# A change to a kernel

A Trainium2 kernel in raw Bass. Each change is traced through the code before it is run; then its result is given, and at the end why.

## The inputs

From the reference program:

~~~python
D_MODEL = 1024
BATCH = 1
SEQ = 1024
DEPTH = 1
GRID_W = 64
CTX_LEN = 256
EPS = 1e-6
ROPE_THETA = 10000.0
Q_BLOCK = 128
BRANCH_WIDTH = D_MODEL // 2
N_BRANCH = 3
DA_HEADS = 4
DA_V_DIM = BRANCH_WIDTH // DA_HEADS
DA_QK_DIM = DA_V_DIM // 2
POOL_WINDOWS = (2, 4, 8, 16)
POOL_GROUPS = 4
POOL_GROUP = BRANCH_WIDTH // POOL_GROUPS
WA_HEAD_DIM = 64
WA_HEADS = BRANCH_WIDTH // WA_HEAD_DIM
WA_KV_HEADS = 2
WA_GROUP = WA_HEADS // WA_KV_HEADS
WA_WINDOW = 128
WA_BLOCK = 128
D_FF = ((8 * D_MODEL + 3 * 256 - 1) // (3 * 256)) * 256
IN_SPLITS = (
    DA_HEADS * 2 * DA_QK_DIM,
    DA_HEADS * 2 * DA_QK_DIM,
    DA_HEADS * DA_V_DIM,
    BRANCH_WIDTH,
    WA_HEADS * WA_HEAD_DIM,
    WA_KV_HEADS * WA_HEAD_DIM,
    WA_KV_HEADS * WA_HEAD_DIM,
    N_BRANCH * D_MODEL,
)
kernel_name = 'hybrid_diffattn_pool_swa_adaln_block'
_drawn_inputs = setup_inputs
def setup_inputs(seed: int = 0) -> dict:
    key = jax.random.key(seed)
    ks = jax.random.split(key, 17)
    def nrm(k, shape, s):
        return jax.random.normal(k, shape, jnp.float32) * s
    return {
        'x': nrm(ks[0], (BATCH, SEQ, D_MODEL), 1.0),
        'c': nrm(ks[1], (BATCH, D_MODEL), 1.0),
        'ctx': nrm(ks[2], (BATCH, CTX_LEN, D_MODEL), 1.0),
        'c_ctx': nrm(ks[3], (D_MODEL,), 1.0),
        'w_ada': nrm(ks[4], (DEPTH, D_MODEL, 6 * D_MODEL), 0.5 * D_MODEL ** -0.5),
        'b_ada': nrm(ks[5], (DEPTH, 6 * D_MODEL), 0.02),
        'norm_g': 1.0 + nrm(ks[6], (DEPTH, 4, D_MODEL), 0.02),
        'w_in': nrm(ks[7], (DEPTH, D_MODEL, IN_WIDTH), D_MODEL ** -0.5),
        'da_lambda': nrm(ks[8], (DEPTH, 4, DA_QK_DIM), 0.1),
        'da_subln_g': 1.0 + nrm(ks[9], (DEPTH, DA_V_DIM), 0.02),
        'pool_w': nrm(ks[10], (DEPTH, POOL_GROUPS, POOL_GROUP, POOL_GROUP), POOL_GROUP ** -0.5),
        'pool_scale': 1.0 + nrm(ks[11], (DEPTH, BRANCH_WIDTH), 0.02),
        'wa_sink': nrm(ks[12], (DEPTH, WA_HEADS), 0.5),
        'w_branch': nrm(ks[13], (DEPTH, N_BRANCH, BRANCH_WIDTH, D_MODEL), BRANCH_WIDTH ** -0.5),
        'w_out': nrm(ks[14], (DEPTH, D_MODEL, D_MODEL), D_MODEL ** -0.5),
        'w_ffn_in': nrm(ks[15], (DEPTH, D_MODEL, 2 * D_FF), D_MODEL ** -0.5),
        'w_ffn_out': nrm(ks[16], (DEPTH, D_FF, D_MODEL), D_FF ** -0.5),
    }
def setup_inputs(seed=0):
    import zlib
    import numpy as np
    out = dict(_drawn_inputs(seed))
    spreads = {}
    factors = {'norm_g': 4.145, 'da_lambda': 5.024, 'da_subln_g': 8.0, 'pool_scale': 8.0, 'wa_sink': 8.0}
    for name, (base, spread) in spreads.items():
        noise = np.random.default_rng([zlib.crc32(name.encode()), seed]).standard_normal(out[name].shape)
        drawn = base * np.exp(spread * noise) if base else spread * noise
        out[name] = jnp.asarray(drawn.astype(out[name].dtype))
    for name, factor in factors.items():
        out[name] = (out[name] * factor).astype(out[name].dtype)
    return out
~~~

## The kernel

This version passes the check below. Parts that the changes do not touch are left out, as marked.

~~~python
import math
from contextlib import ExitStack
import numpy as np
import concourse.bass as bass
from concourse import mybir
F32 = mybir.dt.float32
F32R = mybir.dt.float32r
BF16 = mybir.dt.bfloat16
ALU = mybir.AluOpType
ACT = mybir.ActivationFunctionType
AX = mybir.AxisListType
P = 128
D = 1024
# ... lines 14 to 18 left out
TT = TOK // P
HALF = 512
NH = SEQ // HALF
GRID_W = 64
# ... lines 23 to 28 left out
WA_KV = 2
# ... lines 30 to 70 left out
def mixer_in(nc, sem, block, banks, io, keep):
# ... lines 72 to 76 left out
    UN = [(c, k) for c in range(3) for k in range(KC)]
# ... lines 78 to 81 left out
    before = lambda kinds, p: sum(PAIRS[i] in kinds for i in range(p))
    assert [len(order[k]) for k in "gru"] == [12, 6, 2]
    with ExitStack() as ctx:
        sb = lambda n, s, d=F32: ctx.enter_context(nc.sbuf_tensor(n, s, d))
# ... lines 86 to 95 left out
        v_hi, v_lo = (over(5120 * j, n, [P, KC, 2 * VW], F32R) for j, n in enumerate(("v_hi", "v_lo")))
# ... lines 97 to 106 left out
        t1, u2 = keep["gate_row"][:, 0:HALF], keep["gate_row"][:, HALF:D]
        ctx_full = [keep["gate_row"][:, j * CTX:(j + 1) * CTX] for j in range(4)]
# ... lines 109 to 139 left out
        ss, rs = sb("ss", [P, TT]), sb("rs", [P, TT])
# ... lines 141 to 163 left out
        keep["products"] = (acc_done, NP * PRODUCTS)
# ... lines 165 to 188 left out
        def _(sp):
# ... lines 190 to 231 left out
            sp.wait_ge(turned, len(UN))
# ... lines 233 to 296 left out
        def _(pe):
            def transposes(u):
                c, k = UN[u]
# ... lines 300 to 358 left out
            for j in range(5):
                pe.wait_ge(kl_ready, j + 1)
                if j < 2:
                    pe.wait_ge(full_ready, len(UN))
# ... lines 363 to 401 left out
        def _(act):
            def square(t):
# ... lines 404 to 408 left out
                act.activation(junk, xt[c][:, j, :], ACT.Square, accum_out=ss[:, t:t + 1]).then_inc(sq_done, 1)
            def root(c):
                a, b = CH[c][0], CH[c][-1] + 1
                act.wait_ge(mean_ready, c + 1)
                act.activation(rs[:, a:b], ss[:, a:b], ACT.Sqrt).then_inc(rs_ready, 1)
            def modulate(u):
                c, k = UN[u]
# ... lines 416 to 544 left out
            def first_product(p):
                act.wait_ge(acc_done, p * PRODUCTS + 1)
                if p == 0:
                    for j in range(2):
                        act.wait_ge(lo_ready[j], len(UN) // 2)
# ... lines 550 to 615 left out
        def low_part(eng, u):
            c, k = UN[u]
# ... lines 618 to 627 left out
        def _(pool):
# ... lines 629 to 656 left out
            for u in range(17, len(UN), 2):
# ... lines 658 to 674 left out
        def _(v):
# ... lines 676 to 687 left out
            def mean(c):
                a, b = CH[c][0], CH[c][-1] + 1
                v.wait_ge(sq_done, b)
                v.tensor_scalar(ss[:, a:b], ss[:, a:b], 1.0 / D, EPS, ALU.mult, ALU.add).then_inc(mean_ready, 1)
            def normalise(c):
                a, b = CH[c][0], CH[c][-1] + 1
                v.wait_ge(rs_ready, c + 1)
                ch.link(v.reciprocal(rs[:, a:b], rs[:, a:b]))
                for t in CH[c]:
                    v.tensor_scalar(xt[c][:, t - a, :], xt[c][:, t - a, :], rs[:, t:t + 1], None, ALU.mult).then_inc(xn_ready, 1)
            def unit(u):
                c, k = UN[u]
# ... lines 700 to 714 left out
            ch.link(v.reciprocal(econd[:], econd[:]))
# ... lines 716 to 761 left out
            for u in range(16, len(UN)):
# ... lines 763 to 814 left out
            def target(p, row, half):
                if PAIRS[p] == "r":
                    v.wait_ge(rope_out[row], 32 * (before("r", p) + 1 - row))
                    return xr[row][:, half * HALF:(half + 1) * HALF]
                v.wait_ge(ost_out[row], 16 * before("gu", p))
# ... lines 820 to 822 left out
                return ost[:, 2 * row + half, :]
# ... lines 824 to 854 left out
            def late_sums(p, j, between=lambda: None):
# ... lines 856 to 865 left out
                if j:
                    for a, out in enumerate(outs):
# ... lines 868 to 870 left out
                for k in range(KC):
                    if k == 2:
                        between()
                    for a, out in enumerate(outs):
# ... lines 875 to 947 left out
def diff(nc, sem, block, banks, io, keep):
    psum, ident, neg_lam, o, ss = keep["psum"], keep["ident"], keep["neg_lam"], keep["o"], keep["o_ss"]
# ... lines 950 to 952 left out
    with ExitStack() as ctx:
        sb = lambda n, s, d=F32: ctx.enter_context(nc.sbuf_tensor(n, s, d))
# ... lines 955 to 979 left out
        products_end, last = keep["products"], keep["last_reads"]
# ... lines 981 to 984 left out
        mask = keep["gate_row"][:, 0:3 * P]
        keep["attention"] = {"cleared": (piece_used, 7), "loaded": (stage_in, 32), "products": (av_done, TILES), "late": (piece_used, PIECES), "squares": (sq_done, TILES + 1),
# ... lines 987 to 1045 left out
        def _(pool):
# ... lines 1047 to 1053 left out
            for g, w in enumerate(POOL_WINDOWS):
# ... lines 1055 to 1064 left out
                pool.sem_inc(u_used, 1)
# ... lines 1066 to 1080 left out
        def _(pe):
# ... lines 1082 to 1085 left out
            def scores(i, s):
# ... lines 1087 to 1097 left out
                for c, (c0, w) in enumerate(COLS):
# ... lines 1099 to 1102 left out
            def turn(t, i, what):
                b, bank = use(i, what)
                for n, k in enumerate(KEYS[what]):
# ... lines 1106 to 1108 left out
            def products(t, bank):
                for k in range(TT):
                    mm = pe.matmul(bank[:, 2 * P:3 * P], at[t % 2][:, k, :], val[t // TL % 2][:, k, :], start=(k == 0), stop=(k == TT - 1))
                return mm
            def step(i):
# ... lines 1114 to 1126 left out
                if t >= 1:
# ... lines 1128 to 1130 left out
                    products(t - 1, bank).then_inc(av_done, 1)
# ... lines 1132 to 1135 left out
        def _(act):
# ... lines 1137 to 1149 left out
            def copy_last(i):
# ... lines 1151 to 1166 left out
                else:
                    act.wait_ge(o_ready, t)
                    act.sem_inc(free[b], 1)
            def square(t):
                act.wait_ge(o_ready, t + 1)
                act.wait_ge(sq_done, t + 1)
                act.activation(junk[:], o[:, t:t + 1, :].rearrange("p a n -> p (a n)"), ACT.Square,
                               accum_out=ss[:, t:t + 1]).then_inc(sq_done, 1)
            act.sem_inc(sq_done, 1)
            for s in range(2):
                act.sem_inc(exp_done[s], 1)
# ... lines 1178 to 1198 left out
        def _(v):
# ... lines 1200 to 1203 left out
            def reciprocals(ch, i):
                for s in range(2):
                    v.wait_ge(exp_done[s], i + 2)
                ch.link(v.reciprocal(rec[:, i % 4, :], sums[:, i % 2, :]))
# ... lines 1208 to 1217 left out
            for b in range(2):
                v.sem_inc(free[b], 1)
            v.sem_inc(a_ready, 2)
# ... lines 1221 to 1236 left out
def window(nc, sem, block, banks, io, keep):
    psum, ident, y_hi, y_lo = keep["psum"], keep["ident"], keep["y_hi"], keep["y_lo"]
    o_da, ss, sub_g = keep["o"], keep["o_ss"], keep["sub_g"]
    KU = 2 * TL
    UN = WA_KV * KU
# ... lines 1242 to 1247 left out
    with ExitStack() as ctx:
        sb = lambda n, s, d=F32: ctx.enter_context(nc.sbuf_tensor(n, s, d))
# ... lines 1250 to 1261 left out
        (pw_hi, pw_lo), pw = keep["pw"], keep["wa_pw"]
        row_in_sb = [keep["rows"][:, n, :] for n in range(4)]
        late_row, ones = keep["early"][:, 0:D], keep["early"][:, D:D + P]
        late_rows, gate_row = keep["late_rows"], keep["gate_row"]
# ... lines 1266 to 1273 left out
        qk_in, v_in, v1_in, rows_in, pw_in = keep["qk_in"], sem("wa_v_in"), sem("wa_v1_in"), sem("wa_rows_in"), sem("wa_pw_in")
# ... lines 1275 to 1277 left out
        pw_ready, pooled_ready, late_ready, late_out = sem("wa_pw"), sem("wa_pooled"), sem("wa_late"), sem("wa_late_out")
        ss_ready, root_ready, rms_ready, on_ready, ya_hi_ready = (
            sem(f"wa_{n}") for n in ("ss", "root", "rms", "on", "ya_hi"))
# ... lines 1281 to 1290 left out
            return [0, 1] + [2 + b for b in range(max(blk - 1, 0), min(blk + 2, TL))]
        def blocks(u):
            todo = [(s, k) for s in range(2) for k in range(len(tiles_of(u)))] + [None]
            return [todo[0:4], todo[4:8], todo[8:]]
        def group(u, part):
            return pt[u % 2][:, 4 * part:4 * part + len(blocks(u)[part]), :]
        def spread(u):
            return pt[u % 2][:, 2 * len(tiles_of(u)), :]
        STEPS = UN + 3
        LAST = UN - 1
        POOL_FROM = 9
        COND_STEPS = (0, 1)
        ring = {}
        for i in range(STEPS):
            if 0 <= i - 2 < UN:
                ring["av", i - 2, 0] = len(ring)
            if 0 <= i - 1 < UN:
                for part in range(3):
                    ring["turn", i - 1, part] = len(ring)
            if i in POOL_STEPS:
                ring["pool", POOL_STEPS.index(i), 0] = len(ring)
            for n in range(2):
                if i == COND_STEPS[n]:
                    ring["cond", n, 0] = len(ring)
            for n in range(4):
                if i == ROW_STEPS[n]:
                    ring["row", n, 0] = len(ring)
            if i in DA_STEPS:
                ring["da", DA_STEPS.index(i), 0] = len(ring)
        def slot(what, u, part=0):
            n = ring[what, u, part]
            return n % 4, n // 4
        def last_use(b):
            return free[b], max(n // 4 for n in ring.values() if n % 4 == b) + 2
        def final(what, u):
            b, used = slot(what, u)
            return free[b], used + 2
        keep["branches"] = {"rows": (yc_lo_ready, UN), "ring": [last_use(b) for b in range(4)]}
        def y_part(part, branch, g):
            return part[branch][:, g // NH, g % NH * HALF:(g % NH + 1) * HALF]
        @block.sync
        def _(sp):
            def load_v(kv, landed):
                v = io["vals"][DA_HEADS].rearrange("t p (g d) -> g p t d", g=WA_KV)[kv]
                sp.dma_start(val[kv][:, 2:TT, :], v[:, 0:TL, :]).then_inc(landed, 16)
                sp.dma_start(val[kv][:, 0:2, :], v[:, TL:TT, :]).then_inc(landed, 16)
            sp.wait_ge(*att["cleared"])
            sp.sem_inc(passed, 1)
            load_v(0, v_in)
            for done in ("products", "last_out", "squares"):
                sp.wait_ge(*att[done])
            for i in range(2):
                sp.dma_start(row_in_sb[2 * i], io["b_ada"][0:1, (2 + 3 * i) * D:(3 + 3 * i) * D].to_broadcast([P, D])).then_inc(rows_in, 16)
                sp.dma_start(row_in_sb[2 * i + 1], io["norm_g"][1 + 2 * i:2 + 2 * i, :].to_broadcast([P, D])).then_inc(rows_in, 16)
            sp.wait_ge(*att["late"])
            for n in range(2):
                for part, a in ((0, 0), (1, HD)):
                    src = io["qk"][10 + n, part].rearrange("(s d) n -> d s n", d=HD)
# ... lines 1349 to 1357 stand in the diff
                for s in range(2):
                    sp.wait_ge(sc_done[s], (10, 16)[n])
                cols = slice(CTX + n * HALF, CTX + (n + 1) * HALF)
                load_window_keys(io, sp, 1, (k_st[:, cols], k_sw[:, cols]), HALF, n * HALF, k1_in[n])
            for j in range(2):
                sp.dma_start(keep["b_raw"][j][:], io["w_br"][j]).then_inc(keep["b_in"][j], 16)
            sp.wait_ge(late_out, 16)
        @block.tensor
        def _(pe):
            def use(what, u, part=0):
                b, used = slot(what, u, part)
                pe.wait_ge(free[b], used + 1)
                return b, banks[4 + b]
            def scores(u):
                kv, blk, pair = at(u)
                if u == 0:
                    pe.wait_ge(qk_in, 16 * (8 + WA_GROUP))
                    pe.wait_ge(const_ready, 2)
                if u == KU:
                    pe.wait_ge(q1_in, 16 * 8)
                    pe.wait_ge(kc1_in, 16 * 4)
                    pe.wait_ge(k1_in[0], 16 * 4)
                if u == KU + 6:
                    pe.wait_ge(k1_in[1], 16 * 4)
                band = tiles_of(u)[2]
                width = (len(tiles_of(u)) - 2) * P
                for s in range(2):
                    if u == 0:
                        for done in att["exps"][s]:
                            pe.wait_ge(*done)
                    else:
                        pe.wait_ge(exp_done[s], u + 1)
                    here = slice(blk * P, (blk + 1) * P)
                    q = (y_hi, y_lo)[s][2][:, 2 + pair, here] if kv else q_st[pair][:, s, here]
                    keys = (kc1[:, 0, :], kc1[:, 1, :]) if kv else (k_st[:, 0:CTX], k_sw[:, 0:CTX])
                    pe.matmul(banks[2 * s][:, CTX:HALF], q, keys[0], start=True, stop=False)
                    pe.matmul(banks[2 * s][:, CTX:HALF], q, keys[1], start=False, stop=True)
                    out, cols = banks[2 * s + 1][:, 0:width], slice(band * P, band * P + width)
                    pe.matmul(out, q, k_st[:, cols], start=True, stop=False)
                    pe.matmul(out, q, k_sw[:, cols], start=False, stop=False)
                    sides = slice(0, 3, 2)
                    if width == BAND:
                        mm = pe.matmul(out.rearrange("p (a n) -> p a n", n=P)[:, sides, :], ident_r[:],
                                       mask_r[:].rearrange("p (a n) -> p a n", n=P)[:, sides, :], start=False, stop=True)
                    else:
                        m0 = (band - 2 - (blk - 1)) * P
                        mm = pe.matmul(out, ident_r[:], mask_r[:, m0:m0 + width], start=False, stop=True)
                    mm.then_inc(sc_done[s], 1)
            def turn(u):
                for part, todo in enumerate(blocks(u)):
                    b, bank = use("turn", u, part)
                    for n, block in enumerate(todo):
                        if block is None:
                            pe.wait_ge(spread_ready, u + 1)
                            src = spread(u)
                        else:
                            s, k = block
                            pe.wait_ge(exp_done[s], u + 2)
                            src = e[u % 2][s][:, k * P:(k + 1) * P]
                        mm = pe.transpose(bank[:, n * P:(n + 1) * P], src, ident[:])
                    mm.then_inc(turned[b], 1)
            def products(u):
                kv = at(u)[0]
                if u % KU == 0:
                    pe.wait_ge((v_in, v1_in)[kv], 16 * 2)
                for part in range(3):
                    b, used = slot("turn", u, part)
                    pe.wait_ge(free[b], used + 2)
                b, bank = use("av", u)
                tiles, out = tiles_of(u), bank[:, 0:P]
                for n, k in enumerate(tiles):
                    for s in range(2):
                        mm = pe.matmul(out[s * HD:(s + 1) * HD, :], val[kv][:, k, :], pt[u % 2][:, s * len(tiles) + n, :],
                                       start=(n == 0), stop=(n == len(tiles) - 1))
                mm.then_inc(turned[b], 1)
            def turn_da(g):
                pe.wait_ge(on_ready, g + 1)
                b, bank = use("da", g)
                for n in range(4):
                    mm = pe.transpose(bank[:, n * P:(n + 1) * P], on[:, n, :], ident[:])
                mm.then_inc(turned[b], 1)
            def pool_product(g):
                b, bank = use("pool", g)
                if g == 0:
                    pe.wait_ge(pw_ready, 2)
                weight = [w[:, g // NH, :] for w in (pw_hi, pw_lo)]
                parts_product(pe, bank, weight, (y_part(y_hi, 1, g), y_part(y_lo, 1, g)), True, True).then_inc(turned[b], 1)
            def row_sum(n):
                if n == 0:
                    pe.wait_ge(ones_ready, 1)
                    pe.wait_ge(*att["late"])
                b, bank = use("row", n)
                pe.matmul(bank, ones, late_rows[:, n * HALF:(n + 1) * HALF], start=True, stop=True).then_inc(turned[b], 1)
            def cond_sums(part):
                b, bank = use("cond", part)
                if part == 0:
                    pe.wait_ge(one_ready, 1)
                    pe.wait_ge(*att["loaded"])
                for n in range(KC):
                    mm = pe.matmul(bank[:, n:n + 1], keep["stage"][part][:, n * P:(n + 1) * P], one[:], start=True, stop=True)
                mm.then_inc(turned[b], 1)
            pe.wait_ge(*att["cleared"])
            pe.sem_inc(passed, 1)
            scores(0)
            drain["pe"](drain["steps"][0])
            cond_sums(0)
            drain["pe"](drain["steps"][1])
            scores(1)
            drain["pe"](drain["steps"][2])
            cond_sums(1)
            for i in range(1, STEPS):
                if 2 <= i < UN:
# ... lines 1470 to 1482 stand in the diff
                    pool_product(POOL_STEPS.index(i))
                for n in range(4):
                    if i == ROW_STEPS[n]:
                        row_sum(n)
                if i in DA_STEPS:
                    turn_da(DA_STEPS.index(i))
            pe.wait_ge(pool_lo_ready, GROUPS)
            first["product"](pe, 1)
            for b in range(2):
                pe.wait_ge(*last_use(b))
            pe.wait_ge(yc_lo_ready, UN)
        @block.scalar
        def _(act):
            def exp(u, s):
                keys = len(tiles_of(u)) * P
                act.wait_ge(neg_ready[s], u + 1)
                act.wait_ge(sc_done[s], u + 1)
                if u >= 2:
                    b, used = slot("turn", u - 2, 2)
                    act.wait_ge(turned[b], used + 1)
                act.activation(e[u % 2][s][:, 0:keys], psum[:, 2 * s * HALF + CTX:2 * s * HALF + CTX + keys], ACT.Exp, scale=SCALE,
                               bias=neg_m[:, u % 2, s:s + 1], accum_out=sums[:, u % 2, s:s + 1]).then_inc(exp_done[s], 1)
            def sinks(u):
                act.wait_ge(es_in_ready, u + 1)
                act.activation(es[:, u % 2, :], es[:, u % 2, :], ACT.Exp).then_inc(es_ready, 1)
            def copy_out(u, part):
                b, used = slot("turn", u, part)
                act.wait_ge(turned[b], used + 1)
                out = group(u, part)
                act.activation(out, banks[4 + b][:, 0:len(blocks(u)[part]) * P].rearrange("p (k n) -> p k n", n=P), ACT.Copy)\
                   .then_inc(free[b], 1)
            def output_hi(u):
                kv, blk, pair = at(u)
                act.wait_ge(*final("av", u))
                act.activation(y_hi[2][:, kv * 2 + pair, blk * P:(blk + 1) * P], spread(u), ACT.Copy).then_inc(yc_hi_ready, 1)
            def row_copy(n):
                b, used = slot("row", n)
                act.wait_ge(turned[b], used + 1)
                out = (gate_row, late_row)[n // NH]
                if n == 0:
                    act.wait_ge(cond_done, 2)
                act.activation(out[:, n % NH * HALF:(n % NH + 1) * HALF], banks[4 + b], ACT.Copy).then_inc(sums_read, 1)
                act.wait_ge(sums_read, n + 1)
                act.sem_inc(free[b], 1)
            def da_hi(g):
                b, used = slot("da", g)
                act.wait_ge(turned[b], used + 1)
                act.wait_ge(late_out, 16)
                act.activation(y_part(y_hi, 0, g), banks[4 + b], ACT.Copy, scale=sub_g[:, 0:1]).then_inc(ya_hi_ready, 1)
                act.activation(branch_full[0], banks[4 + b], ACT.Copy, scale=sub_g[:, 0:1]).then_inc(da_full, 1)
                act.wait_ge(da_full, g + 1)
                act.sem_inc(free[b], 1)
            def pool_hi(g):
                b, used = slot("pool", g)
                act.wait_ge(turned[b], used + 1)
                scale = pscale[:, g // NH:g // NH + 1]
                act.activation(y_part(y_hi, 1, g), banks[4 + b], ACT.Copy, scale=scale).then_inc(pooled_ready, 1)
# ... lines 1540 to 1543 left out
                act.sem_inc(free[b], 1)
            act.wait_ge(*att["cleared"])
            act.sem_inc(passed, 1)
            for done in att["exps"]:
                act.wait_ge(*done[0])
            for s in range(2):
                act.sem_inc(exp_done[s], 1)
            for b in range(2):
                act.sem_inc(free[b], 1)
            for i in range(STEPS):
                if i < 2:
                    drain["act"](drain["steps"][i])
                if i < UN:
                    exp(i, 0)
                    exp(i, 1)
                if i == 1:
                    act.sem_inc(free[3], 1)
                    drain["act"](drain["steps"][2])
                    act.wait_ge(*att["last_out"])
                    act.sem_inc(free[2], 1)
                if i < UN:
                    sinks(i)
                if 0 <= i - 1 < UN:
                    copy_out(i - 1, 0)
                if 0 <= i - 2 < UN:
                    output_hi(i - 2)
                if UN - 3 <= i < UN:
                    if i == UN - 3:
                        act.wait_ge(pooled_ready, GROUPS)
                    first["act"](act, i - UN + 3)
                if i == 3:
                    act.wait_ge(ss_ready, 1)
                    act.activation(ss[:], ss[:], ACT.Sqrt).then_inc(root_ready, 1)
                for n in range(4):
                    if i == ROW_STEPS[n]:
                        row_copy(n)
                if i in DA_STEPS:
                    da_hi(DA_STEPS.index(i))
                if i in POOL_STEPS:
                    pool_hi(POOL_STEPS.index(i))
        def sinks(eng, u):
            kv, blk, pair = at(u)
            head = kv * WA_GROUP + 2 * pair
            for s in range(2):
                eng.wait_ge(neg_ready[s], u + 1)
            eng.tensor_tensor(es[:, u % 2, :], neg_m[:, u % 2, :], sink[:, head:head + 2], ALU.add).then_inc(es_in_ready, 1)
        def widen(eng, u):
            eng.wait_ge(rec_ready, u + 1)
            if u >= 2:
                eng.wait_ge(yc_lo_ready, u - 1)
            eng.tensor_copy(spread(u).rearrange("p (s d) -> p s d", s=2), rec[:, u % 4, :].unsqueeze(2).to_broadcast([P, 2, HD]))\
               .then_inc(spread_ready, 1)
        def output_lo(eng, u):
            kv, blk, pair = at(u)
            eng.wait_ge(yc_hi_ready, u + 1)
            here = (slice(None), kv * 2 + pair, slice(blk * P, (blk + 1) * P))
            eng.tensor_tensor(y_lo[2][here], spread(u), y_hi[2][here].bitcast(F32), ALU.subtract).then_inc(yc_lo_ready, 1)
        @block.gpsimd
        def _(pool):
            pool.wait_ge(*att["products"])
# ... lines 1604 to 1618 stand in the diff
                    pool.wait_ge(da_lo_ready, g)
                nc.gpsimd.tensor_tensor(on[:], o_da[:, 4 * g:4 * g + 4, :],
                                        ss[:, 4 * g:4 * g + 4].unsqueeze(2).to_broadcast([P, 4, P]), ALU.mult).then_inc(on_ready, 1)
            def branch_lo(branch, g):
                full, done = ((da_full, da_lo_ready), (pool_full, pool_lo_ready))[branch]
                pool.wait_ge(full, g + 1)
                pool.tensor_tensor(y_part(y_lo, branch, g), branch_full[branch], y_part(y_hi, branch, g).bitcast(F32), ALU.subtract).then_inc(done, 1)
            normed(0)
            for i in range(POOL_FROM, STEPS):
                if i - 3 >= POOL_FROM:
                    output_lo(pool, i - 3)
                if POOL_FROM <= i - 1 < UN:
                    widen(pool, i - 1)
                if i < UN:
                    sinks(pool, i)
                if i - 1 in POOL_STEPS:
                    branch_lo(1, POOL_STEPS.index(i - 1))
                if i == POOL_FROM:
                    branch_lo(1, 0)
                if i - 1 in DA_STEPS:
                    branch_lo(0, DA_STEPS.index(i - 1))
                if i + 1 in DA_STEPS[1:]:
                    normed(DA_STEPS.index(i + 1))
                if UN - 2 <= i <= UN:
                    first["pool"](pool, i - UN + 2)
        @block.vector
        def _(v):
            def maximum(ch, u, s):
                kv, blk, pair = at(u)
                keys, head = len(tiles_of(u)) * P, kv * WA_GROUP + 2 * pair + s
                v.wait_ge(sc_done[s], u + 1)
                ch.link(v.tensor_reduce(mx[:, s:s + 1], psum[:, 2 * s * HALF + CTX:2 * s * HALF + CTX + keys], AX.X, ALU.max))
                v.tensor_scalar(neg_m[:, u % 2, s:s + 1], mx[:, s:s + 1], -SCALE, nsink[:, head:head + 1], ALU.mult, ALU.min)\
                 .then_inc(neg_ready[s], 1)
            def reciprocals(ch, u):
                for s in range(2):
                    v.wait_ge(exp_done[s], u + 2)
                v.wait_ge(es_ready, u + 1)
                ch.link(v.tensor_tensor(sums[:, u % 2, :], sums[:, u % 2, :], es[:, u % 2, :], ALU.add))
                if u >= 4:
                    v.wait_ge(spread_ready, u - 3)
                v.reciprocal(rec[:, u % 4, :], sums[:, u % 2, :]).then_inc(rec_ready, 1)
            def copy_out(u, part):
                b, used = slot("turn", u, part)
                v.wait_ge(turned[b], used + 1)
                v.tensor_copy(group(u, part), banks[4 + b][:, 0:len(blocks(u)[part]) * P].rearrange("p (k n) -> p k n", n=P))\
                 .then_inc(free[b], 1)
            def output(u):
                b, used = slot("av", u)
                if u == 0:
                    for done in ("last_out", "squares"):
                        v.wait_ge(*att[done])
                v.wait_ge(turned[b], used + 1)
                b2, used2 = slot("turn", u, 2)
                v.wait_ge(free[b2], used2 + 2)
                v.tensor_tensor(spread(u), banks[4 + b][:, 0:P], spread(u), ALU.mult).then_inc(free[b], 1)
            ch = Chain(v, dve)
            v.wait_ge(*att["cleared"])
            v.sem_inc(passed, 1)
            v.memset(one[:], 1.0).then_inc(one_ready, 1)
            v.wait_ge(const_ready, 3)
            for i in range(STEPS):
                if i - 1 in COND_STEPS:
                    n = COND_STEPS.index(i - 1)
                    b, used = slot("cond", n)
                    v.wait_ge(small_in, 32)
                    v.wait_ge(turned[b], used + 1)
                    ins = v.tensor_tensor(m2[:, n * KC:(n + 1) * KC], banks[4 + b][:, 0:KC], bias_t[:, (3 + n) * KC:(4 + n) * KC], ALU.add)
                    ins.then_inc(free[b], 1)
                    v.wait_ge(free[b], used + 2)
                if i - 1 == COND_STEPS[-1]:
                    v.tensor_copy(B2[:], m2[:, 0:KC]).then_inc(cond_done, 1)
                    v.scalar_tensor_tensor(out=A2[:], in0=m2[:, KC:2 * KC], scalar=1.0, in1=norm_t[:, 2, :], op0=ALU.add,
                                           op1=ALU.mult).then_inc(cond_done, 1)
                if i < UN:
                    maximum(ch, i, 0)
                if 0 <= i - 3 < POOL_FROM:
                    output_lo(v, i - 3)
                if 0 <= i - 1 < UN:
                    reciprocals(ch, i - 1)
                    if i - 1 < POOL_FROM:
                        widen(v, i - 1)
                if i < UN:
# ... lines 1702 to 1707 stand in the diff
                if 0 <= i - 2 < UN:
                    output(i - 2)
# ... lines 1710 to 1718 stand in the diff
    first = {"hi": sem("mg_w0_hi"), "lo": sem("mg_w0_lo"), "acc": sem("mg_acc")}
    def product(pe, i, ks=range(BC)):
        pe.wait_ge(first["lo"], i + 1)
        for k in ks:
            mm = wide_product(pe, [banks[2 * i + n] for n in range(NH)], (w0_hi[:, i, k, :], w0_lo[:, i, k, :]),
                              [(y_hi[i][:, k, n * HALF:(n + 1) * HALF], y_lo[i][:, k, n * HALF:(n + 1) * HALF])
                               for n in range(NH)], k == 0, k == BC - 1)
        if k == BC - 1:
            mm.then_inc(first["acc"], 1)
    def hi(act, i):
        if i == 0:
            act.wait_ge(keep["b_in"][0], 16)
        act.activation(w0_hi[:, i], keep["b_raw"][0][:, i], ACT.Copy).then_inc(first["hi"], 1)
    def lo(pool, i):
        pool.wait_ge(first["hi"], i + 1)
        pool.tensor_tensor(w0_lo[:, i], keep["b_raw"][0][:, i], w0_hi[:, i].bitcast(F32), ALU.subtract).then_inc(first["lo"], 1)
    first["product"], first["act"], first["pool"] = product, hi, lo
    keep["merge_first"] = first
def merge(nc, sem, block, banks, io, keep):
    y_hi, y_lo, m = keep["y_hi"], keep["y_lo"], keep["m"]
    psum, first, done = keep["psum"], keep["merge_first"], keep["branches"]
    with ExitStack() as ctx:
        sb = lambda n, s, d=F32: ctx.enter_context(nc.sbuf_tensor(n, s, d))
        w_raw, w_in = keep["b_raw"], keep["b_in"]
        w_hi, w_lo = zip(*[[sb(f"b_{n}{j}", [P, 3, BC, P], F32R) for n in ("hi", "lo")] for j in range(2)])
        g = [sb(f"b_g{j}", [P, 3, SEQ]) for j in range(2)]
        tmp = sb("b_tmp", [P, SEQ])
        g_in = [sem(f"mg_g_in{j}") for j in range(2)]
        w_hi_ready, w_lo_ready, m_ready, taken, dve = (sem(f"mg_{n}") for n in ("w_hi", "w_lo", "m", "taken", "dve"))
        acc_done = first["acc"]
        gates = io["gates"].rearrange("i m p n -> m p i n")
        order = lambda t: (2, 0, 1) if t == KC - 1 else (0, 1, 2)
        keep["merge"] = {"rows": (m_ready, KC), "early_rows": (m_ready, KC - 1), "products": (acc_done, 3 * KC),
                         "branch2": (acc_done, 3 * KC - 2), "branch0": (acc_done, 3 * KC - 1), "tile6": (acc_done, 3 * KC - 3),
                         "banks": [(taken, 3 * KC - 3 + r) for r in range(4)], "cleared": (w_lo_ready, KC - 1)}
        @block.sync
        def _(sp):
            for j in range(2):
                sp.dma_start(keep["stage"][j][:], io["w_out"][j * P:(j + 1) * P, :]).then_inc(keep["o_in"][j], 16)
            sp.wait_ge(*done["rows"])
            for j in range(2):
                sp.dma_start(g[j][:], gates[j]).then_inc(g_in[j], 16)
            for t in range(2, KC):
                j = t % 2
                if t == 2:
                    sp.wait_ge(first["lo"], 3)
                else:
                    sp.wait_ge(w_lo_ready, t - 2)
                sp.dma_start(w_raw[j][:], io["w_br"][t]).then_inc(w_in[j], 16)
                sp.wait_ge(m_ready, t - 1)
                sp.dma_start(g[j][:], gates[t]).then_inc(g_in[j], 16)
        @block.tensor
        def _(pe):
            first["product"](pe, 2)
            for t in range(1, KC):
                pe.wait_ge(w_lo_ready, t)
                for a, i in enumerate(order(t)):
                    n = 3 * t + a
# ... lines 1777 to 1805 left out
        def _(v):
            ch = Chain(v, dve)
            for t in range(KC):
                out = m[:, t, :]
                v.wait_ge(g_in[t % 2], 16 * (t // 2 + 1))
                for a, i in enumerate(order(t)):
# ... lines 1812 to 1823 left out
def residual_ffn_in(nc, sem, block, banks, io, keep):
    psum, ident, m, h2, b1_hi, b1_lo = (keep[n] for n in ("psum", "ident", "m", "h2", "b1_hi", "b1_lo"))
    A2, B2, row = keep["A2"], keep["B2"], keep["gate_row"]
# ... lines 1827 to 1830 left out
    with ExitStack() as ctx:
        sb = lambda n, s, d=F32: ctx.enter_context(nc.sbuf_tensor(n, s, d))
        w_in = keep["o_in"] + [sem(f"rs_w_in{j}") for j in range(2, 6)]
        before, passed, m_first = keep["merge"], sem("rs_passed"), sem("rs_m_first")
# ... lines 1835 to 1837 left out
        with ExitStack() as first:
            fb = lambda n, s, d=F32: first.enter_context(nc.sbuf_tensor(n, s, d))
# ... lines 1840 to 1842 left out
            ss, rs = fb("o_ss", [P, 2, 2]), fb("o_rs", [P, 2, 2])
# ... lines 1844 to 1847 left out
        acc_done, ss_ready, mean_ready, root_ready, taken = (sem(f"rs_{n}") for n in ("acc", "ss", "mean", "root", "taken"))
# ... lines 1849 to 1867 left out
        t1, u2 = row[:, 0:HALF], row[:, HALF:SEQ]
# ... lines 1869 to 1883 left out
        keep["ffn"] = {"products": (prod_done, FC * PRODUCTS), "three": (prod_done, FC * PRODUCTS - 4),
# ... lines 1885 to 1908 left out
        def _(sp):
            sp.wait_ge(*before["cleared"])
            sp.sem_inc(passed, 1)
# ... lines 1912 to 1970 left out
        def _(pe):
# ... lines 1972 to 1990 left out
            pe.sem_inc(passed, 1)
# ... lines 1992 to 2040 left out
            pe.sem_inc(prod_done, PRODUCTS + 1)
# ... lines 2042 to 2059 left out
        def _(act):
# ... lines 2061 to 2064 left out
            def square(t):
# ... lines 2066 to 2068 left out
                act.activation(junk[:], psum[:, 2 * (t % 2) * HALF:2 * (t % 2 + 1) * HALF], ACT.Square,
                               accum_out=ss[:, t % 2, 0:1]).then_inc(ss_ready, 1)
                act.wait_ge(mean_ready, 2 * t + 1)
                act.activation(rs[:, t % 2, 0:1], ss[:, t % 2, 0:1], ACT.Sqrt).then_inc(root_ready, 1)
            def square_x(t):
                act.wait_ge(x_ready, t + 1)
                act.wait_ge(ss_ready, 2 * t + 1)
                act.activation(junk[:], x[t % 2][:], ACT.Square, accum_out=ss[:, t % 2, 1:2]).then_inc(ss_ready, 1)
                act.wait_ge(mean_ready, 2 * t + 2)
                act.activation(rs[:, t % 2, 1:2], ss[:, t % 2, 1:2], ACT.Sqrt).then_inc(root_ready, 1)
# ... lines 2079 to 2113 left out
            act.sem_inc(passed, 1)
            act.wait_ge(*before["branch2"])
            for k in FIRST:
# ... lines 2117 to 2120 left out
                if k == KC - 1:
                    act.wait_ge(*before["products"])
                act.wait_ge(w_in[PLACE[k]], 16 if k in FIRST[:6] else 32)
                act.activation(w_hi[:, k, :], w_raw[PLACE[k]], ACT.Copy).then_inc(w_hi_ready, 1)
            act.sem_inc(m_hi_ready, 1)
# ... lines 2126 to 2151 left out
            act.sem_inc(fw_hi_ready, PRODUCTS)
# ... lines 2153 to 2223 left out
        def _(pool):
# ... lines 2225 to 2228 left out
            def half_sums(t):
# ... lines 2230 to 2237 left out
                if t == LAST - 1:
                    pool.sem_inc(fw_lo_ready, PRODUCTS)
# ... lines 2240 to 2254 left out
            pool.sem_inc(passed, 1)
# ... lines 2256 to 2289 left out
        def _(v):
# ... lines 2291 to 2336 left out
            v.sem_inc(passed, 1)
# ... lines 2338 to 2344 left out
            for t in range(TL):
# ... lines 2346 to 2348 left out
                v.tensor_scalar(ss[:, t % 2, 0:1], ss[:, t % 2, 0:1], 1.0 / D, EPS, ALU.mult, ALU.add).then_inc(mean_ready, 1)
                v.wait_ge(root_ready, 2 * t + 1)
                ch.link(v.reciprocal(root(0), root(0)))
                if t:
                    v.wait_ge(turned, t)
                ch.link(v.scalar_tensor_tensor(out=xn[:], in0=acc, scalar=root(0), in1=row[:], op0=ALU.mult, op1=ALU.mult))
                v.sem_inc(taken, 1)
# ... lines 2356 to 2360 left out
                v.tensor_scalar(ss[:, t % 2, 1:2], ss[:, t % 2, 1:2], 1.0 / D, EPS, ALU.mult, ALU.add).then_inc(mean_ready, 1)
                v.wait_ge(root_ready, 2 * t + 2)
                ch.link(v.reciprocal(root(1), root(1)))
# ... lines 2364 to 2429 left out
            def finish(p, q, ch):
# ... lines 2431 to 2445 left out
                for n, part in enumerate((o[:, 0, :], z[:])):
# ... lines 2447 to 2480 left out
            v.sem_inc(f_ready, 4)
# ... lines 2482 to 2513 left out
def ffn_out_buffers(nc, sem, io, keep):
# ... lines 2515 to 2517 left out
    with ExitStack() as ctx:
        sb = lambda n, s, d=F32: ctx.enter_context(nc.sbuf_tensor(n, s, d))
# ... lines 2520 to 2522 left out
        b["row"] = sb("late_row", [P, D])
# ... lines 2524 to 2526 left out
        b["junk"], b["ss"] = sb("u_junk", [P, D], BF16), sb("u_ss", [P, 12])
# ... lines 2528 to 2611 left out
def ffn_out(nc, sem, block, banks, io, keep):
    T, AHEAD = TL // 2, 4
    end_of = lambda i: (i + 1) * PRODUCT_STEPS - 1
    b, cuts, before = keep["ffn_out"], keep["ffn_out_cuts"], keep["ffn"]
    low, high, x, row, junk, ss = (b[n] for n in ("low", "high", "x", "row", "junk", "ss"))
# ... lines 2617 to 2620 left out
    ss_ready, mean_ready, root_ready, y_ready, out_ready, stored, dve = (
        sem(f"fo_{n}") for n in ("ss", "mean", "root", "y", "out", "stored", "dve"))
# ... lines 2623 to 2627 left out
    def _(sp):
        sp.wait_ge(*before["products"])
        for s in range(SECONDS):
            cuts["second"](sp, s)
        for s in range(6, STEPS):
# ... lines 2633 to 2636 left out
            if s == 3 * PRODUCT_STEPS:
                for t in range(T):
                    sp.dma_start(x[t][:], io["x_mid"][t]).then_inc(x_in[t], 16)
                sp.dma_start(row[:], io["late_row"].to_broadcast([P, D])).then_inc(row_in, 16)
# ... lines 2641 to 2647 left out
        for n, part in enumerate(LAST_PARTS):
# ... lines 2649 to 2695 left out
    def _(act):
# ... lines 2697 to 2700 left out
        def squares(n, rows, ready, count, done):
            for t in range(T):
# ... lines 2703 to 2705 left out
                act.activation(junk[:, 0:n], rows(t), ACT.Square, accum_out=ss[:, (8 if n < D else 0) + t:(9 if n < D else 1) + t])\
                   .then_inc(done, 1)
        for s in range(2, STEPS):
            if s == 4:
                act.wait_ge(*before["products"])
# ... lines 2711 to 2719 left out
            if s == end_of(P2) + RING + 3:
                act.wait_ge(mean_ready, 1)
                act.activation(ss[:, 0:T], ss[:, 0:T], ACT.Sqrt).then_inc(root_ready, 1)
# ... lines 2723 to 2725 left out
        for t in range(T):
# ... lines 2727 to 2729 left out
            act.activation(junk[:, 0:HALF], X[t], ACT.Square, accum_out=ss[:, n:n + 1]).then_inc(ss_ready, 1)
            act.wait_ge(mean_ready, t + 2)
            act.activation(ss[:, n:n + 1], ss[:, n:n + 1], ACT.Sqrt).then_inc(root_ready, 1)
    @block.vector
    def _(v):
# ... lines 2735 to 2740 left out
        def lower(t):
            v.scalar_tensor_tensor(out=low[:, t, :], in0=low[:, t, :], scalar=ss[:, t:t + 1], in1=row[:], op0=ALU.mult, op1=ALU.mult)\
# ... lines 2743 to 2750 left out
        for s in range(2, STEPS):
# ... lines 2752 to 2760 left out
            if s == end_of(P2) + RING + 2:
                v.wait_ge(ss_ready, T)
                v.tensor_scalar(ss[:, 0:T], ss[:, 0:T], 1.0 / D, EPS, ALU.mult, ALU.add).then_inc(mean_ready, 1)
            if s == end_of(P2) + RING + 4:
                v.wait_ge(row_in, 16)
                v.wait_ge(root_ready, 1)
                ch.link(v.reciprocal(ss[:, 0:T], ss[:, 0:T]))
# ... lines 2768 to 2772 left out
            if s == end_of(P7) + RING + 2:
                v.wait_ge(sq_high, T)
                v.tensor_scalar(ss[:, 8:12], ss[:, 8:12], 1.0 / D, EPS, ALU.mult, ALU.add).then_inc(rest_ready, 1)
        for t in range(T):
            v.tensor_tensor(right(high, t), right(high, t), row[:, HALF:D], ALU.mult).then_inc(weighed, 1)
        v.wait_ge(rest_ready, 1)
        for t in range(T):
            n = T + t
            one = ss[:, n:n + 1]
            v.wait_ge(ss_ready, n + 1)
            v.tensor_scalar(one, one, 1.0 / D, ss[:, 8 + t:9 + t], ALU.mult, ALU.add).then_inc(mean_ready, 1)
            v.tensor_tensor(left(high, t), X[t], row[:, 0:HALF], ALU.mult).then_inc(weighed, 1)
            v.wait_ge(root_ready, t + 2)
            ch.link(v.reciprocal(one, one))
# ... lines 2787 to 2791 left out
def tables():
    f = np.float32
    rows = SEQ // GRID_W
    row = np.repeat(np.arange(rows, dtype=f), GRID_W)
# ... lines 2796 to 2798 left out
    ang = np.concatenate([row[:, None] * inv, col[:, None] * inv], axis=-1).astype(f)
# ... lines 2800 to 2811 left out
def lay_out(x, c, ctx, c_ctx, w_ada, b_ada, norm_g, w_in, da_lambda, da_subln_g, pool_w, pool_scale, wa_sink,
# ... lines 2813 to 2827 left out
    return {
# ... lines 2829 to 2832 left out
        "sub_g": a(np.asarray(da_subln_g)[0].reshape(P, 1)), "pool_w": a(np.asarray(pool_w)[0].transpose(1, 0, 2)),
# ... lines 2834 to 2836 left out
SCRATCH = {"qk": [13, 2, P, TOK], "u": [BC, P, SEQ], "late": [P, 2 * D], "vals": [DA_HEADS + 1, TT, P, P],
           "gates": [3, KC, P, SEQ], "f": [FC, P, SEQ], "fs": [FC // 2, P, 4, HALF], "x_mid": [TL, P, D], "late_row": [1, D]}
def program(nc, io, upto=99):
    with ExitStack() as ctx:
        lasting = lambda name: ctx.enter_context(nc.semaphore(name))
        taken = []
        def sem(name):
            taken.append(nc.alloc_semaphore(name=name))
            return taken[-1]
        tensor = lambda stack, n, s, d=F32, side="left": stack.enter_context(nc.sbuf_tensor(n, s, d, side=side))
        psum = ctx.enter_context(nc.psum_tensor("psum", [P, 8 * HALF], F32))
        banks = [psum[:, i * HALF:(i + 1) * HALF] for i in range(8)]
        keep = {"psum": psum, "silu_x": tensor(ctx, "silu_x", [P, KC]), "ident": tensor(ctx, "ident", [P, P]),
                "neg_lam": tensor(ctx, "neg_lam", [P, 1]), "sub_g": tensor(ctx, "sub_g_sb", [P, 1]),
                "gate_row": tensor(ctx, "gate_row", [P, D]),
# ... lines 2852 to 2855 left out
        keep["pw"] = [overlay(nc, skip, n, [P, 4, P], F32R, "right") for skip, n in ((0, "pool_w_hi"), (4 * P, "pool_w_lo"))]
# ... lines 2857 to 2872 left out
        live = [keep["products"][0], keep["last_gate"][0]] + [out[0] for out in keep["gates_out"]] + \
# ... lines 2874 to 2883 left out
        rest = keep["gate_row"][:, HALF:]
# ... lines 2885 to 2896 left out
        if True:
            keep["b_raw"] = [tensor(ys, f"b_raw{j}", [P, 3, BC, P]) for j in range(2)]
            for j, part in enumerate(("hi", "lo")):
# ... lines 2900 to 2937 left out
    io = {k: nc.dram_tensor(f"in_{k}", a.shape, mybir.dt.from_np(a.dtype), kind="ExternalInput").ap()
          for k, a in laid.items()}
    for k, shape in SCRATCH.items():
        io[k] = nc.dram_tensor(f"{k}_dram", shape, F32, kind="Internal").ap()
# ... lines 2942 to 2945 left out
~~~

## The check

Each version is built for the chip and then run in the instruction-level simulator with its race detector on. The run must end, and the outputs must be finite and agree with the reference within bounds. A version can fail by a data race, a semaphore race, a deadlock, NaN or inf, wrong values, a read of memory that it has not written, or a refusal by the build. The simulator fills memory that was never written with NaN and refuses most reads of bytes that still belong to an earlier tile. The race detector takes semaphore waits and drains, with what follows from them, as order. Queue order serves between TensorE's matmuls and transposes, except in the row-tile case below; on another engine it does not order a compute instruction's write after an earlier compute instruction's read, whatever the distance. It also counts as data races, when nothing orders them, two engines on one PSUM bank and 32-partition quadrant, reads included; two matmuls from different row tiles of one tiling mode into one bank and quadrant; and two Pool instructions in which different Q7 cores both read or both write the same 16 partitions, the cores being counted from each operand's start partition. A wait on an engine's compute instruction covers its earlier compute instructions. Most reads of SBUF or PSUM bytes last written under another tensor's name are refused, padding included.

## Change 1, to the kernel above

~~~diff
--- before.py
+++ after.py
@@ -1349,9 +1349,9 @@
                     for s, y in enumerate((y_hi, y_lo)):
                         sp.dma_start(y[2][a:a + HD, 2 + n, :].bitcast(F32), src[:, s, 0:SEQ]).then_inc(q1_in, 16)
             sp.wait_ge(sums_read, 4)
+            sp.dma_start(pw[:], io["pool_w"]).then_inc(pw_in, 16)
             load_v(1, v1_in)
             load_window_keys(io, sp, 1, (kc1[:, 0, :], kc1[:, 1, :]), CTX, SEQ, kc1_in)
-            sp.dma_start(pw[:], io["pool_w"]).then_inc(pw_in, 16)
             sp.wait_ge(late_ready, 1)
             sp.dma_start(io["late_row"], late_row[0:1]).then_inc(late_out, 16)
             for n in range(2):
@@ -1470,13 +1470,13 @@
                     scores(i)
                 if i == UN + 1:
                     first["product"](pe, 0, range(2, BC))
-                if 0 <= i - 2 < UN:
-                    products(i - 2)
                 if i == UN:
                     for s in range(2):
                         pe.wait_ge(exp_done[s], UN + 1)
                     pe.wait_ge(da_lo_ready, GROUPS)
                     first["product"](pe, 0, range(2))
+                if 0 <= i - 2 < UN:
+                    products(i - 2)
                 if 0 <= i - 1 < UN:
                     turn(i - 1)
                 if i in POOL_STEPS:
@@ -1604,15 +1604,17 @@
             pool.memset(ones, 1.0).then_inc(ones_ready, 1)
             pool.wait_ge(rows_in, 64)
             ch = Chain(pool, pool_step)
-            for i, out in enumerate((gate_row[:], late_row)):
+            def row(i, out):
                 pool.wait_ge(sums_read, 2 * i + 2)
                 ch.link(pool.tensor_tensor(out, out, row_in_sb[2 * i], ALU.add))
                 ch.link(pool.tensor_tensor(out, out, row_in_sb[2 * i + 1], ALU.mult))
-            pool.sem_inc(late_ready, 1)
+            row(0, gate_row[:])
             pool.wait_ge(pw_in, 16)
             pool.tensor_copy(pw_hi[:], pw[:]).then_inc(pw_ready, 1)
             pool.wait_ge(pw_ready, 1)
             pool.tensor_tensor(pw_lo[:], pw[:], pw_hi[:].bitcast(F32), ALU.subtract).then_inc(pw_ready, 1)
+            row(1, late_row)
+            pool.sem_inc(late_ready, 1)
             pool.wait_ge(rms_ready, 1)
             def normed(g):
                 if g:
@@ -1702,6 +1704,9 @@
                     maximum(ch, i, 1)
                     if i < POOL_FROM:
                         sinks(v, i)
+                if i == 5:
+                    v.wait_ge(root_ready, 1)
+                    v.reciprocal(ss[:], ss[:]).then_inc(rms_ready, 1)
                 if i == 3:
                     v.wait_ge(*att["squares"])
                     v.tensor_scalar(ss[:], ss[:], 1.0 / DA_V, EPS, ALU.mult, ALU.add).then_inc(ss_ready, 1)
@@ -1710,9 +1715,6 @@
                 if 0 <= i - 1 < UN:
                     copy_out(i - 1, 1)
                     copy_out(i - 1, 2)
-                if i == 3:
-                    v.wait_ge(root_ready, 1)
-                    v.reciprocal(ss[:], ss[:]).then_inc(rms_ready, 1)
 def merge_first(nc, sem, banks, keep):
     w0_hi, w0_lo = keep["w0_parts"]
     y_hi, y_lo = keep["y_hi"], keep["y_lo"]
~~~

### Trace

1. The hunks in order.
 - sync: the `pw` load (semaphore `pw_in`) moves ahead of `load_v(1, v1_in)` and the `kc1` load.
 - tensor: at `i == UN`, `first["product"](pe, 0, range(2))` (banks 0, 1) with its waits on `exp_done` and `da_lo_ready` now precedes `products(i - 2)`.
 - gpsimd: the two-row loop becomes `row(i, out)`. The `pw_hi`/`pw_lo` split now runs between `row(0, gate_row[:])` and `row(1, late_row)`, and `late_ready` is raised after the latter.
 - vector: the reciprocal of `ss` (`root_ready`, `rms_ready`) moves from the end of step 3 to the middle of step 5.

2. Numbers: D is 1024 and SEQ is `SEQ // HALF` halves of 512. With TL = 8 (1024 rows over 128), KU = 16, UN = 32 and STEPS = 35. `POOL_FROM` is 9. `POOL_STEPS`, `DA_STEPS` and `ROW_STEPS` are left out, so only bounds that follow from printed code may be used.

3. Does the moved `pw` load lose a guard? It stays below `sp.wait_ge(sums_read, 4)`. The printed `load_v` holds only two DMAs; the body of `load_window_keys` is not printed. The skill's DMA page says issue order does not order completion, so position relative to these loads never protected bytes by itself. Each load has its own semaphore, and `pw` still has one load of 16, matching `pool.wait_ge(pw_in, 16)`.

4. Can sync and gpsimd now wait on each other? Gpsimd needs `pw_in` before it raises `late_ready`; sync waits `late_ready` only after issuing `pw`. So the chain is `sums_read` 4, `pw` load, `pw_in`, split, `row(1)`, `late_ready`, `late_out`. `sums_read` comes from `row_copy(n)` on scalar, needing `row_sum(n)`; that needs `ones_ready`, raised by gpsimd before any of this. `row_copy(0)` also wants `cond_done` 2, raised by vector at step `COND_STEPS[-1] + 1 = 2`. No cycle arises.

5. Is anything read too early in the split or the rows? `row(0)` waits for `sums_read >= 2`, both halves of `gate_row`; `row(1)` waits for 4, both halves of `late_row`. `rows_in` 64 stands above both. The split waits `pw_in`, and `pw_lo` waits `pw_ready >= 1` for `pw_hi`. The tensor engine still waits `pw_ready` 2. `late_ready` follows the last `ch.link`, as it did; Chain's body is left out.

6. Could the earlier writes of `pw_hi`/`pw_lo` strike rows still in use? They were formerly after both row updates, now before `row(1)` reads `row_in_sb[2]`, `row_in_sb[3]` and `late_row`. Overlap with `late_row` was already impossible: the old split ran beside the `late_out` DMA reading it, with nothing between. Overlap with `keep["rows"]` depends on allocation lines left out; no printed line shows one. Older users of that space stay covered, since `pw_in` implies `sums_read` 4.

7. The vector move: scalar takes the root at step 3 after `ss_ready`; vector waits `root_ready` at step 5, then writes `ss` in place. Gpsimd reads `ss` only after `rms_ready`. Order of the bytes holds.

8. Could delay until step 5 deadlock the tensor engine in `turn_da(0)`? Vector at step 5 first needs `scores(5)`, so a first DA step of 4 would be fatal. But `branch_lo(0, ...)` runs only where `i - 1 in DA_STEPS` with i from 9, and the tensor engine needs `da_lo_ready` to reach GROUPS; every DA step is therefore at least 8. A POOL step before 8 waits only `pw_ready`, which no longer needs `row(1)` and never needs `rms_ready`.

9. Step 32 on the tensor engine: do the early waits need `products(30)`? `exp_done` 33 comes from `exp(31, s)`, needing `sc_done` 32 and `turn(29)`, issued at step 30. For `da_lo_ready`, the worst case is last DA step 31, so gpsimd serves it at step 32: `output_lo(29)` needs `products(29)`, issued at 31; `widen(31)` needs `reciprocals(31)`, which vector runs before `output(30)`, and `yc_lo_ready` 30, just raised. `da_hi` at scalar step 31 follows `output_hi(29)`. Nothing needs `products(30)`. A DA step of 32 would have hung before the change too.

10. Banks: `first["product"]` keeps its waits, so readers of banks 0 and 1 are finished; scalar's exp itself waited `neg_ready`. `products(30)` uses a bank from 4 to 7 with its own `free` wait. Its place in `ring` is unchanged, before `turn(31)`. The k = 0, 1 group stays open in banks 0, 1 until step 33, with no other group there.

11. Weighing: no printed line fails. The riskiest new access is the earlier `pw_hi` write; `pool.wait_ge(pw_in, 16)` behind `sums_read` 4 closes its older users, leaving only an unseen overlap with the rows. The forecast is a pass.

Verdict before the run: it passes the check (chance of passing: 88 in 100).

### Result

The version passed the check. It also gave the right result on a Trainium2 chip.

## Why change 1 passed

A near version deadlocked:

~~~text
DeadlockException: Deadlock detected!
simulate(): machine quiescent with 15 timeline(s) still parked — deadlock:
  Core 0: PE waits for ACT, ACT waits for PL, PL waits for PE.
  The program has branches, so an instruction said to be still to come may never run.
  Core 0: PE is stuck at I-8631 (Matmult, kernel.py:1106): da_free1 (Sem220) is 47 and must be >= 48. ACT I-10426 (Activation, kernel.py:1148) would add 1, but comes 1 instruction after I-10424, where ACT is stuck; 1 more instruction would add to it.
  Core 0: ACT is stuck at I-10424 (Activation, ke
~~~

From that version to this one:

~~~diff
--- before.py
+++ after.py
@@ -1703,9 +1703,9 @@
                 if i < UN:
                     maximum(ch, i, 1)
+                    if i < POOL_FROM:
+                        sinks(v, i)
                 if i == 5:
                     v.wait_ge(root_ready, 1)
                     v.reciprocal(ss[:], ss[:]).then_inc(rms_ready, 1)
-                    if i < POOL_FROM:
-                        sinks(v, i)
                 if i == 3:
                     v.wait_ge(*att["squares"])
~~~

The inserted `if i == 5:` block follows the call `sinks(v, i)`, and the easiest break there is for the call to end up inside that block. What keeps it right is the line `if i < POOL_FROM:` directly under `if i < UN:`. Vector then runs `sinks` for u = 0 to 8, Pool for 9 to 31, and `es_in_ready` rises once per unit, 32 times.

In the near version the call sits under `if i == 5:`, so Vector raises `es_in_ready` only at step 5. Scalar's `sinks(0)` waits `es_in_ready` 1. Vector's `reciprocals(ch, 0)` at step 1 waits `es_ready` 1, so step 5 is never reached. Pool's own `sinks` come after `pool.wait_ge(*att["products"])`, likely the wait that the message gives as PL on PE. PE is stuck on `da_free1` (47 of 48); that increment comes from a drained step of the preceding stage, which Scalar issues after its `sinks(0)`. I-10424 is likely that Activation, since the message is cut off. The rule comes from the code: a wait whose count grows by one each step, as the one on `es_in_ready` does here, needs its semaphore's increments to have reached that count at every step.

The remaining moves keep their waits: `rms_ready` still follows `root_ready`, and `pw_in` still guards the split.

The trace in hindsight. Steps 7 to 9 decided it: the reciprocal keeps its order, and the early PE waits need nothing from `products(30)`; the recount gives `exp_done` 33 and `yc_lo_ready` 30 as stated. No step walked `sinks(v, i)` beside the inserted block, where the near version failed, so that risk was left unexamined.

Step 8 is false in "waits only `pw_ready`": `pool_product` also calls `use("pool", g)`, which waits `free[b]` to reach `used + 1`, and the `pw_ready` wait stands only at g == 0. Its conclusion survives.

Step 6's overlap of `pw_hi`/`pw_lo` with the rows rested on left-out allocation lines, and steps 8 and 9 on unprinted `DA_STEPS` and `POOL_STEPS`. The pass, in the simulator and on the chip, settles these doubts for this version.

To carry over. When a conditional block is inserted beside a per-step call in an unrolled loop, check which condition the call ends up under, and count its semaphore increments at the first step and at the hand-over to the other engine.
